# Transformer block: attention and SSM branches, gated merge, mixture of experts

A Trainium2 kernel in Tile, and a series of changes to it. Each change is traced through the code, then its result is given.

The kernel normalises the input, projects it, and writes gates, SSM output and most of the attention output to DRAM buffers. Most matrix products run on TensorE as three matmuls over a high and a low half (as in `mm3`), with `split` making the halves on ScalarE and VectorE. Python generators (`gates`, `att_pair`, `early`) are interleaved by `weave`, so projection, attention and branch work share the engines. `early` multiplies the SSM branch by its gate; the merge loop does so for the attention branch and sums the two into the `M` pages that `out_proj` reads; `moe` then streams expert weights through a ring of twelve pages and scatters or accumulates the expert results. Pool slots, released after a tile's last accessor, and the tracked reads and writes of each tile order the whole.

## The inputs

The reference program's inputs, by name, type and shape:

~~~text
x: float32 [1, 1024, 1024]
meta_tokens: float32 [16, 1024]
norm_mix_g: float32 [1, 1024]
w_in: float32 [1, 1024, 4096]
ssm_lambda_re: float32 [1, 32, 64]
ssm_lambda_im: float32 [1, 32, 64]
ssm_log_dt: float32 [1, 32]
ssm_b_re: float32 [1, 32, 64, 16]
ssm_b_im: float32 [1, 32, 64, 16]
ssm_c_re: float32 [1, 32, 16, 64]
ssm_c_im: float32 [1, 32, 16, 64]
ssm_d: float32 [1, 512]
ssm_glu_w: float32 [1, 512, 512]
ssm_glu_b: float32 [1, 512]
w_branch_attn: float32 [1, 512, 1024]
w_branch_ssm: float32 [1, 512, 1024]
w_out: float32 [1, 1024, 1024]
norm_ffn_g: float32 [1, 1024]
router_group_w: float32 [1, 1024, 4]
router_group_b: float32 [1, 4]
router_expert_w: float32 [1, 1024, 32]
router_expert_b: float32 [1, 32]
expert_w1: float32 [1, 32, 1024, 512]
expert_w3: float32 [1, 32, 1024, 512]
expert_w2: float32 [1, 32, 512, 1024]
norm_final_g: float32 [1024]
~~~

## The kernel

This version passes the check below. Parts that the changes do not touch are left out, as marked.

~~~python
import math
from itertools import chain, islice
from contextlib import ExitStack
import numpy as np
import concourse.bass as bass
import concourse.tile as tile
from concourse import mybir
from concourse._compat import with_exitstack
from concourse.masks import make_identity
F32 = mybir.dt.float32
F32R = mybir.dt.float32r
BF = mybir.dt.bfloat16
I32 = mybir.dt.int32
U32 = mybir.dt.uint32
AF = mybir.ActivationFunctionType
OP = mybir.AluOpType
PSUM = bass.MemoryType.PSUM
DRAM = bass.MemoryType.DRAM
D = 1024
S = 1024
NM = 16
L = S + NM
NT = S // 128
KD = D // 128
HD = 64
G = 32
CH = 16
T = 8
NCH = L // T
NE = 32
FF = 512
EPS = 1e-6
BIG = 1.0e30
RN = 12582912.0
OOB = 1 << 24
SSM_STEPS = 24
WA, WB = 20, 28
NS = 0, 0, 0, 0, 1, 0, 0, 1, 0
GA = 12
NG, NL, GT, XB = ((0, 3), (3, 6), (6, 9)), (2, 2, 0), 2, 6
CL = (0, 512), (512, 768), (768, 1024)
SF, MF, GP, GL = 21, 3, (2, 2, 2), 2
MQ = tuple((n, {'m': 6, 'ms': 2}[n]) for n in ('m', 'm', 'ms', 'm'))
MR = 6
CH3 = ((0, 352), (352, 696), (696, 1040))
CHV = ((0, 272), (272, 656), (656, 1040))
CH2 = ((NM, NM + 512), (NM + 512, L))
def _f(ap):
    return ap.bitcast(F32)
def weave(main, fill, n_main, n_fill):
    done = 0
    for k in range(n_main):
        next(main, None)
        while done * n_main < (k + 1) * n_fill:
            next(fill, None)
            done += 1
def drain(*gens):
    for g in gens:
        for _ in g:
            pass
@with_exitstack
def tile_block(ctx, tc, i, out):
    nc = tc.nc
    V, A, P = nc.vector, nc.scalar, nc.gpsimd
    def pool(c, name, bufs=1, side=None, **kw):
        return c.enter_context(tc.tile_pool(name=name, bufs=bufs, side=side, reuse_waits="tile", **kw))
    def bcast(src, n):
        return bass.AP(tensor=src.tensor, offset=src.offset, ap=[[0, 128], [1, n]])
    con = pool(ctx, "con")
    dr = pool(ctx, "dr", space=DRAM)
    ident = con.tile([128, 128], F32, name="ident")
    make_identity(nc, ident)
    u_d = dr.tile([512, T, NCH], F32, name="u_d")
    y_d = dr.tile([512, T, 128], F32, name="y_d")
    attn_d = dr.tile([512, S], F32, name="attn_d")
    s_d = dr.tile([512, S], F32, name="s_d")
    gate_d = dr.tile([2 * D, S], F32, name="gate_d")
    h2_d = dr.tile([S, D], F32, name="h2_d")
    hg_d = dr.tile([S, D], F32, name="hg_d")
    tab_d = dr.tile([1024, NE * 4], I32, name="tab_d")
    ye_d = dr.tile([2 * S, D], F32, name="ye_d")
    def split(h, l, src, heng=None, leng=None):
        a = (A if heng is None else heng).copy(h, src)
        return a.ins, (V if leng is None else leng).tensor_sub(l, src, _f(h)).ins
    def rstd(p, r, ss, part=None):
        n, w = ss.shape
        a = p.tile([128, w], F32, name=f"rs_a{w}")[:n]
        b = p.tile([128, w], F32, name=f"rs_b{w}")[:n]
        t = p.tile([128, w], I32, name=f"rs_t{w}")[:n]
        V.tensor_scalar(a, ss, 1.0 / D, EPS if part is None else part, op0=OP.mult, op1=OP.add)
        V.tensor_scalar(t, a.bitcast(I32), 1, None, op0=OP.logical_shift_right)
        V.tensor_scalar(r.bitcast(I32), t, -1.0, 1597463007.0, op0=OP.mult, op1=OP.add)
        V.tensor_scalar(a, a, -0.5, None, op0=OP.mult)
        for _ in range(3):
            if w == 1:
                V.scalar_tensor_tensor(b, r, a, r, op0=OP.mult, op1=OP.mult)
            else:
                V.tensor_mul(b, r, r)
                V.tensor_mul(b, b, a)
            q = V.scalar_tensor_tensor(r, b, 1.5, r, op0=OP.add, op1=OP.mult)
        return q.ins
    def scale(other, dst, x, r, g):
        if other:
            A.activation(dst, x, AF.Copy, scale=r)
            P.tensor_mul(dst, dst, g)
        else:
            V.scalar_tensor_tensor(dst, x, r, g, op0=OP.mult, op1=OP.mult)
    def mm3(ps, wh, wl, xh, xl, first, last):
        nc.tensor.matmul(ps, lhsT=wh, rhs=xh, start=first, stop=False)
        nc.tensor.matmul(ps, lhsT=wh, rhs=xl, start=False, stop=False)
        nc.tensor.matmul(ps, lhsT=wl, rhs=xh, start=False, stop=last)
    with ExitStack() as ca:
# ... lines 113 to 115 left out
        def load_w(srcs, pl=wp, bufs=2):
            r = wp.tile([128, 8, 128], F32, name="wr", bufs=2)
            k0 = 0
            for s in srcs:
                n = s.shape[1]
                nc.sync.dma_start(r[:, k0:k0 + n, :], s)
                k0 += n
            h = pl.tile([128, 8, 128], F32R, name="wh", bufs=bufs)
            l = pl.tile([128, 8, 128], F32R, name="wl", bufs=bufs)
            split(h[:, :k0], l[:, :k0], r[:, :k0])
            return h, l
        win = i["w_in"].rearrange("(k p) c -> p k c", p=128)
        gb = con.tile([128, 4], F32, name="glb")
        ei = con.tile([128, 128], I32, name="ei")
        with ExitStack() as cx:
            xp = pool(cx, "xp", side="right")
            xh = xp.tile([128, KD, L], F32R, name="xh")
            xl = xp.tile([128, KD, L], F32R, name="xl")
            gp = pool(cx, "gp", bufs=2, side="right")
            def proj(col, chunks, evac):
                h, l = load_w([win[:, :, col:col + 128]])
                for n0, n1 in chunks:
                    t = ps.tile([128, 512], F32, name="mm", bufs=2)
                    for k in range(KD):
                        mm3(t[:, :n1 - n0], h[:, k, :], l[:, k, :], xh[:, k, n0:n1], xl[:, k, n0:n1], k == 0, k == KD - 1)
                    evac(t, n0, n1)
                    yield
            def gates():
                def weights(m):
                    return load_w([win[:, :, 2048 + m * 128:2176 + m * 128]])
                ws = [weights(m) for m in range(2)]
                yield
                for m in range(16):
# ... lines 149 to 151 left out
                    for n0, n1 in CH2:
                        t = ps.tile([128, 512], F32, name="mm", bufs=2)
                        for k in range(KD):
                            mm3(t, h[:, k, :], l[:, k, :], xh[:, k, n0:n1], xl[:, k, n0:n1], k == 0, k == KD - 1)
                        gt = gp.tile([128, 512], F32, name="gt")
# ... lines 157 to 162 left out
            with ExitStack() as c2:
                par = pool(c2, "par")
                with ExitStack() as c1:
                    p = pool(c1, "n1", bufs=2)
                    g = p.tile([128, D], F32, name="g", bufs=1)
                    def norms(lu, mark):
                        ss = p.tile([128, NT + 1], F32, name="ss", bufs=1)
                        r = p.tile([128, NT + 1], F32, name="rr", bufs=1)
                        z = p.tile([128, 512], BF, name="z", bufs=1)
                        V.memset(z, 0.0)
                        tp = ps.tile([128, 512], F32, name="qk", bufs=2)
# ... lines 174 to 176 left out
                        for g_, (t0, t1) in enumerate(NG):
                            xs = {}
                            for t in range(t0, t1):
                                n = 128 if t else NM
                                x = xs[t] = p.tile([128, D], F32, name="x", bufs=XB)
# ... lines 182 to 184 left out
                                sq = p.tile([128, D], BF, name="sq", bufs=1)
# ... lines 186 to 188 left out
                            for t in chain(range(max(t0, 1), t1), range(t0, 1)):
                                n, c0 = (128, NM + (t - 1) * 128) if t else (NM, 0)
                                xn = p.tile([128, D], F32, name="xn", bufs=2)
                                scale(NS[t], xn[:n], xs[t][:n], r[:n, t:t + 1], g[:n])
                                for hf in range(2):
                                    tp = ps.tile([128, 4, 128], F32, name="tr", bufs=3)
# ... lines 195 to 202 left out
                    def load_u():
                        for b in range(4):
                            U.append(load_w([win[:, :, 1536 + b * 128:1664 + b * 128]], p, UB))
                            ut.append(p.tile([128, T, NCH], F32, name="ut", bufs=4))
                            yield
                    def ssm_in():
                        for n0, n1 in CHV:
                            for b in range(4):
                                t = ps.tile([128, 512], F32, name="mm", bufs=2)
                                for k in range(KD):
                                    mm3(t[:, :n1 - n0], U[b][0][:, k, :], U[b][1][:, k, :], xh[:, k, n0:n1], xl[:, k, n0:n1],
                                        k == 0, k == KD - 1)
                                A.copy(ut[b][:, :, n0 // T:n1 // T], t[:, :n1 - n0].rearrange("p (c t) -> p t c", t=T))
                                if n1 == L:
                                    nc.sync.dma_start(u_d[b * 128:b * 128 + 128], ut[b])
                                yield
                    prep, U, ut, mark = {}, [], [], []
                    UB, PRE = 4, 0
                    lu = load_u()
                    drain(norms(lu, mark))
                    next(gen)
                    sp_ = ssm_prep(tc, par, i, bcast, prep)
                    si = ssm_in()
                    for _ in range(PRE):
                        next(si)
                    with tc.issue_after(mark[-1]):
                        drain(sp_)
                    drain(si)
                with ExitStack() as c1:
                    sm = ssm(tc, pool(c1, "ssm"), ps, ident, u_d, y_d, prep)
                    weave(sm, gen, SSM_STEPS, SF)
                    drain(sm)
            P.memset(ei, OOB)
# ... lines 236 to 240 left out
            st = {}
            with ExitStack() as c6:
                nc.sync.dma_start(gb, i["glu_b"])
                gl = glu(tc, pool(c6, "glu", bufs=2, side="right"), gp, ps, i, load_w, mm3, split, gb, y_d, s_d)
                next(gl)
                drain(islice(gen, MF), att_proj(tc, ap, aq[0], ps, proj, ident, 0, st), gl)
            aq[1] = pool(c3, "aq1", bufs=2)
            for hp in range(3):
                pair = att_pair(tc, ap, ps, ident, hp, st, attn_d)
                fill = chain(att_proj(tc, ap, aq[(hp + 1) % 2], ps, proj, ident, hp + 1, st), islice(gen, GP[hp]))
                weave(pair, fill, 16, 8 + GP[hp])
                drain(fill, pair)
            dst = []
            pair = att_pair(tc, ap, ps, ident, 3, st, attn_d, dst)
            pg = [aq[0].tile([128, n], F32R, name=nm, bufs=2)[:, :S] for n, nm in ((S, "qs"), (L, "kh"), (L, "kl")) for _ in range(2)]
            vp = aq[0].tile([128, 9, 2, 2, HD], F32R, name="V", bufs=1).rearrange("p a b c d -> p (a b c d)")
            pg += [vp[:, n * S:n * S + S] for n in range(2)]
            sh, sl = pg[:4], pg[4:]
            def load_s(src, h, l, k, n=128):
                a = wp.tile([128, 2, 512], F32, name="wr", bufs=2)[:n]
                nc.sync.dma_start(a, src[k * 128:k * 128 + n])
                split(h[k][:n], l[k][:n], a.rearrange("p a b -> p (a b)"))
            def rows():
                for k in range(4):
                    load_s(s_d, sh, sl, k)
                    yield
            fill = chain(rows(), islice(gen, GL))
            weave(pair, fill, 4, GL + 4)
            drain(fill)
        with ExitStack() as c4:
            c5 = ExitStack()
            p = pool(c5, "br", side="right")
            ah, al = ([x[:, k] for k in range(4)] for x in (p.tile([128, 4, S], F32R, name=n) for n in ("ah", "al")))
            p = pool(c5, "gat", side="right", bufs=2)
            wa, wb = (i[n].rearrange("(k p) c -> p k c", p=128) for n in ("w_branch_attn", "w_branch_ssm"))
            def branch(m, q, h, l, h_, l_, name):
                c = slice(q * 512, q * 512 + 512)
                t = ps.tile([128, 512], F32, name=name, bufs=2)
                for k in range(4):
                    mm3(t, h[:, k], l[:, k], h_[k][:, c], l_[k][:, c], k == 0, k == 3)
                return t
            def gate(row, m, q):
                g = p.tile([128, 512], F32, name="ga" if row else "gb")
                d = gate_d[row * D + m * 128:row * D + m * 128 + 128, q * 512:q * 512 + 512]
                nc.sync.dma_start(g, d)
                return g, d
            def early():
                for m in range(KD):
                    if m % 2 == 0:
                        w = load_w([wb[:, :, (m + n) * 128:(m + n) * 128 + 128] for n in range(2)])
                    for q in range(2):
                        g, d = gate(1, m, q)
                        V.tensor_mul(g, g, branch(m, q, *(x[:, m % 2 * 4:m % 2 * 4 + 4] for x in w), sh, sl, "mm"))
                        nc.sync.dma_start(d, g)
                        yield
                    if m < 4:
                        load_s(attn_d, ah, al, m, 128 if m < 3 else 64)
            dst += ah, al
            fill = early()
            weave(pair, fill, 12, 2 * KD)
            drain(pair, fill)
            c3.close()
            con3 = pool(ctx, "con3")
            mp = pool(ctx, "mp")
            M = [[mp.tile([128, 4, 512], F32R, name=n, bufs=b).rearrange("p a (b c) -> p (a b) c", b=2) for _ in range(2)]
                 for n, b in MQ]
            wop = [pool(ctx, "wo0"), None]
            wo = i["w_out"].rearrange("(k p) c -> p k c", p=128)
            W = [None, None]
            def load_wo(hf):
                W[hf] = []
                for q in range(4):
                    if hf:
                        hl = [wop[1].tile([128, 2, 512], F32R, name="w1", bufs=8) for _ in range(2)]
                    else:
                        if q % 2 == 0:
                            pg = [wop[0].tile([128, 4, 512], F32R, name="w", bufs=4) for _ in range(2)]
                        hl = [x[:, q % 2 * 2:q % 2 * 2 + 2] for x in pg]
                    W[hf] += [[x[:, k] for x in hl] for k in range(2)]
                    r = wp.tile([128, 2, 512], F32, name="wr", bufs=2)
                    nc.sync.dma_start(r, wo[:, 2 * q:2 * q + 2, hf * 512:hf * 512 + 512])
                    split(*hl, r)
                    yield
            w0 = load_wo(0)
            def weights(m):
                return load_w([wa[:, :, (m + n) * 128:(m + n) * 128 + 128] for n in range(2)])
            nxt = weights(0)
            for m in range(KD):
                at = m % 2 * 4
                if not at:
                    w, nxt = nxt, weights(m + 2) if m + 2 < KD else None
                for q in range(2):
                    (g_, _), (ga, _) = gate(1, m, q), gate(0, m, q)
                    V.tensor_mul(ga, ga, branch(m, q, *(x[:, at:at + 4] for x in w), ah, al, "mm"))
                    P.tensor_add(ga, ga, g_)
                    for r in range(2):
                        mh, ml = M[2 * q + r]
# ... lines 338 to 344 left out
            rp = pool(ctx, "raw", side="right")
            rt = out_proj(tc, c4, pool, ps, i, ident, M, W, h2_d, hg_d, tab_d, rstd, bcast, con, con3, ei)
    moe(tc, ctx, pool, i, ident, rt, ye_d, tab_d, h2_d, hg_d, split, con, out, rp, mp, *wop, scale)
def ssm_prep(tc, p, i, bcast, out):
    nc = tc.nc
    V, A, P = nc.vector, nc.scalar, nc.gpsimd
    def W(name, shape=(128, G), dt=F32, bufs=1):
        return p.tile(list(shape), dt, name=name, bufs=bufs)
# ... lines 353 to 360 left out
    def rnd(o, x, scale):
        V.tensor_scalar(o, x, scale, RN, op0=OP.mult, op1=OP.add)
        V.tensor_scalar(o, o, -RN, None, op0=OP.add)
# ... lines 364 to 413 left out
    BA, BB = (W(n, (128, G, CH)) for n in ("BA", "BB"))
# ... lines 415 to 439 left out
    def powers(nm, top, r1, i1):
        R, I = W(nm + "r", (128, G, top + 1)), W(nm + "i", (128, G, top + 1))
# ... lines 442 to 488 left out
    def b16(t):
        return t[:, :, None].to_broadcast([128, G, CH])
# ... lines 491 to 500 left out
def ssm(tc, p, ps, ident, u_d, y_d, prep):
    nc = tc.nc
    V, A, P = nc.vector, nc.scalar, nc.gpsimd
    pa, pb, Lr, Li, d8, BA, BB, C1, C2, sg, nsg, dd = (
        prep[n] for n in ("pa", "pb", "Lr", "Li", "d8", "BA", "BB", "C1", "C2", "sg", "nsg", "dd"))
    def W(name, shape=(128, G), dt=F32, bufs=1):
        return p.tile(list(shape), dt, name=name, bufs=bufs)
    N = NCH - 1
# ... lines 509 to 511 left out
    for blk in range(4):
        gs = slice(8 * blk, 8 * blk + 8)
        def bj(t, n):
            return t[:, gs, None, :].to_broadcast([128, 8, n, CH])
        def lj(t, n, rev=False):
            v = t[:, 0:n, gs]
            if rev:
                v = v[:, ::-1, :]
            return v.rearrange("p j g -> p g j")[:, :, :, None].to_broadcast([128, 8, n, CH])
        yield
        RC, RS = (W(n, (128, 8, 9, 16), bufs=2) for n in ("RC", "RS"))
# ... lines 523 to 529 left out
        RC, RS = (x.rearrange("p g a b -> p g (a b)")[:, :, :N] for x in (RC, RS))
# ... lines 531 to 539 left out
        E = W("E", (128, 8, 128), bufs=2)
        for g0 in (0, 4):
            tp = ps.tile([128, 4, 128], F32, name="tr", bufs=3)
# ... lines 543 to 545 left out
        KP = W("KP", (CH, 8, 128))
        for g0 in (0, 4):
            tp = ps.tile([128, 4, 128], F32, name="tr", bufs=3)
# ... lines 549 to 555 left out
        M = Ms[blk % 2]
# ... lines 557 to 559 left out
        U = W("U", (128, 8, NCH), bufs=2)
# ... lines 561 to 565 left out
        for g0, g1 in ((0, 3), (3, 6), (6, 8)):
            bp = ps.tile([128, 3, N], F32, name="qk", bufs=2)
# ... lines 568 to 583 left out
        Y = W("Y", (128, 8, 128), bufs=1)
        for h in range(2):
            yp = ps.tile([128, 512], F32, name="qk", bufs=2).rearrange("p (a b) -> p a b", a=4)
# ... lines 587 to 600 left out
def glu(tc, p, gp, ps, i, load_w, mm3, split, gb, y_d, s_d):
    nc = tc.nc
    V, A, P = nc.vector, nc.scalar, nc.gpsimd
    yh = p.tile([128, 4, S], F32R, name="yh", bufs=1)
    yl = p.tile([128, 4, S], F32R, name="yl", bufs=1)
    yd = y_d.rearrange("f t c -> f (t c)")
    def load(k, q):
        y = p.tile([128, 512], F32, name="y", bufs=2)
        nc.sync.dma_start(y, yd[k * 128:k * 128 + 128, q * 512:q * 512 + 512])
        return y
# ... lines 611 to 616 left out
    for m in range(4):
        h, l = load_w([wg[:, :, m * 128:m * 128 + 128]])
        for q in range(2):
            y = p.tile([128, 512], F32, name="y", bufs=2).rearrange("p (t c) -> p t c", t=T)
            nc.sync.dma_start(y, y_d[m * 128:m * 128 + 128, :, q * 64:q * 64 + 64])
            t = ps.tile([128, 512], F32, name="mm", bufs=2)
# ... lines 623 to 625 left out
            sg = gp.tile([128, 512], F32, name="gt").rearrange("p (c t) -> p c t", t=T)
# ... lines 627 to 630 left out
def att_proj(tc, p, pq, ps, proj, ident, hp, st):
    nc = tc.nc
    V, A, P = nc.vector, nc.scalar, nc.gpsimd
    if True:
        qs = [pq.tile([128, S], F32R, name="qs", bufs=2) for _ in range(2)]
        k1 = [pq.tile([128, L], F32R, name="kh", bufs=2) for _ in range(2)]
        k2 = [pq.tile([128, L], F32R, name="kl", bufs=2) for _ in range(2)]
        def ev_q(t, n0, n1):
            n, m = n1 - n0, n0 - NM
            for e in range(2):
                a, b = slice(64 * e, 64 * e + 64), slice(64 - 64 * e, 128 - 64 * e)
                A.copy(qs[e][a, m:m + n], t[a, :n])
                V.tensor_sub(qs[e][b, m:m + n], t[a, :n], _f(qs[e][a, m:m + n]))
        def ev_k(t, n0, n1):
            n = n1 - n0
            for e in range(2):
                a, b = slice(64 * e, 64 * e + 64), slice(64 - 64 * e, 128 - 64 * e)
                A.copy(k1[e][a, n0:n1], t[a, :n])
                A.copy(k1[e][b, n0:n1], t[a, :n])
                V.tensor_sub(k2[e][a, n0:n1], t[a, :n], _f(k1[e][a, n0:n1]))
                V.tensor_sub(k2[e][b, n0:n1], t[a, :n], _f(k1[e][a, n0:n1]))
        Vt = pq.tile([128, 9, 2, 2, HD], F32R, name="V", bufs=1)
        if hp == 3:
            Vf = _f(Vt).rearrange("p a b c d -> p (a b c d)")[:, :9 * 128].rearrange("p (a b d) -> p a b d", a=9, b=2)
        def ev_v(t, n0, n1):
            vf = p.tile([128, 384], F32, name="vf")
            A.copy(vf[:, :n1 - n0], t[:, :n1 - n0])
            tp = ps.tile([128, 4, 2, HD], F32, name="tr", bufs=3)
# ... lines 659 to 684 left out
def att_pair(tc, p, ps, ident, hp, st, attn_d, dst=None):
    nc = tc.nc
    V, A, P = nc.vector, nc.scalar, nc.gpsimd
    qs, k1, k2, Vt = st[hp]
    if True:
        for e in range(2):
            for j in range(4):
                wts = []
                for qi in (2 * j, 2 * j + 1):
                    W = NM + 128 * (qi + 1)
                    be = p.tile([128, L], F32, name="be", bufs=4)
                    pr = p.tile([128, L], F32, name="pr", bufs=2)
                    nch = (W + 511) // 512
                    step = -(-W // nch // 8) * 8
                    for c0 in range(0, W, step):
                        c1 = min(W, c0 + step)
                        z = ps.tile([128, 512], F32, name="qk", bufs=2)
# ... lines 702 to 714 left out
                po = ps.tile([128, 512], F32, name="pv", bufs=1)[:, :256]
                q1 = 2 * j + 1
                items = [(8, 2)] + [(kt, 2) for kt in range(q1)] + [(q1, 1)]
                for b0 in range(0, len(items), 2):
                    blk = items[b0:b0 + 2]
                    tp = ps.tile([128, 2, 2, 128], F32, name="tr", bufs=3)
                    wh = p.tile([128, 2, 2, 128], F32R, name="wth", bufs=3)
                    wl = p.tile([128, 2, 2, 128], F32R, name="wtl", bufs=3)
# ... lines 723 to 748 left out
                if dst is None or e == 0:
                    ao = p.tile([64, 256], F32, name="ao")
# ... lines 751 to 762 left out
def out_proj(tc, c4, pool, ps, i, ident, M, W, h2_d, hg_d, tab_d, rstd, bcast, con, con3, ei):
    nc = tc.nc
    V, A, P = nc.vector, nc.scalar, nc.gpsimd
    p = pool(c4, "op", bufs=2)
    tri = con.tile([128, 128], BF, name="tri")
    ones = con.tile([128, 128], BF, name="ones")
    V.memset(ones, 1.0)
    P.affine_select(out=tri, in_=ones, pattern=[[1, 128]], base=0, channel_multiplier=-1, compare_op=OP.is_gt, fill=0.0)
    ie = con.tile([128, NE], F32, name="ie")
    P.iota(ie, pattern=[[1, NE]], base=0, channel_multiplier=0, allow_small_or_imprecise_dtypes=True)
    eg = con.tile([128, 4, 8], F32, name="eg")
    P.iota(eg, pattern=[[1, 4], [0, 8]], base=0, channel_multiplier=0, allow_small_or_imprecise_dtypes=True)
    tokf = con.tile([128, NT], F32, name="tokf")
    P.iota(tokf, pattern=[[128, NT]], base=0, channel_multiplier=1, allow_small_or_imprecise_dtypes=True)
    pay = con.tile([128, NT, 2, 4], I32, name="pay")
    P.iota(pay, pattern=[[128, NT], [0, 2], [0, 4]], base=0, channel_multiplier=1)
    rb = con.tile([128, 36], F32, name="rb")
    nc.scalar.dma_start(rb, bcast(i["router_b"], 36))
    lgs = [con.tile([128, 40], F32, name=f"lg{k}") for k in range(2)]
    for lg in lgs:
        P.memset(lg[:, 36:40], -3e38)
    rw = p.tile([128, KD, 36], F32, name="rw", bufs=1)
    nc.scalar.dma_start(rw, i["router_w"].rearrange("(k p) c -> p k c", p=128))
    gc = con.tile([128, KD], F32, name="gc")
    nc.scalar.dma_start(gc, i["norm_ffn_gc"])
    V.tensor_mul(rw, rw, gc[:, :, None].to_broadcast([128, KD, 36]))
    g2 = p.tile([128, D], F32, name="g2", bufs=1)
    nc.scalar.dma_start(g2, bcast(i["norm_ffn_g"], D))
    OH = con.tile([128, NT, NE], BF, name="OH")
    srow = _f(ei)
    P.iota(srow, pattern=[[NE, 128]], base=0, channel_multiplier=0, allow_small_or_imprecise_dtypes=True)
    num = p.tile([128, NT, 2], F32, name="num", bufs=1)
    P.iota(num[:, :, 0:1], pattern=[[0, NT], [0, 1]], base=0, channel_multiplier=1, allow_small_or_imprecise_dtypes=True)
    P.iota(num[:, :, 1:2], pattern=[[128, NT], [0, 1]], base=-2048, channel_multiplier=0, allow_small_or_imprecise_dtypes=True)
    nb = p.tile([128, NT, 2], BF, name="nb", bufs=1)
    V.tensor_copy(nb, num)
    acc = p.tile([128, 1], F32, name="acc", bufs=1)
    V.memset(acc, 2048.0)
    idx = con3.tile([128, 1], I32, name="idx")
    rows = con3.tile([128, NT, 2], I32, name="rows")
    puts, xl = [], []
    for t in range(NT):
        ts = slice(t * 128, t * 128 + 128)
        h2 = p.tile([128, D], F32, name="h2")
        hg = p.tile([128, KD, 128], F32, name="hg", bufs=1)
        xl.append(nc.sync.dma_start(h2, i["x"][ts, :]).ins)
        c = slice(t % 2 * 128, t % 2 * 128 + 128)
        ss = p.tile([128, 3], F32, name="ss")
        r = p.tile([128, 1], F32, name="rs_r")
        sq = p.tile([128, 512], BF, name="sq", bufs=1)
        lp = ps.tile([128, 512], F32, name="pv", bufs=1)
        parts = ((0, 512), (512, 1024)) if t < NT - 1 else CL
        for n, (c0, c1) in enumerate(parts):
            cs, w, hf = slice(c0, c1), c1 - c0, c0 // 512
            wc = slice(c0 - hf * 512, c1 - hf * 512)
            o = ps.tile([128, 512], F32, name="mm", bufs=2)[:, :w]
# ... lines 819 to 827 left out
            tp = ps.tile([128, 4, 128], F32, name="tr", bufs=3)
            hT = p.tile([128, 4, 128], F32, name="hT", bufs=2)
# ... lines 830 to 842 left out
    tab = con.tile([128, NE, 4], I32, name="tab")
    tk = con.tile([128, NE], F32, name="tk")
    lp = ps.tile([128, 512], F32, name="qk", bufs=2)
# ... lines 846 to 850 left out
    ov = con.tile([128, NE], F32, name="ov")
    cum = con.tile([128, NE], F32, name="cum")
    one = con.tile([128, NE], F32, name="one")
    nov = con.tile([128, 1], I32, name="nov")
# ... lines 855 to 861 left out
    def finish(q, x):
        with tc.issue_after(q):
            put()
        read = nc.sync.dma_start(tab, tab_d[0:128].rearrange("p (e w) -> p e w", w=4)).ins
        with tc.issue_after(x):
            V.tensor_copy(tk, tab[:, :, 0])
        return read
    return dict(tab=tab, ov=ov, cum=cum, nov=nov, tk=tk, hold=hold, stored=stored, idx=idx, xl=xl, finish=finish)
def route(nc, tc, p, ps, t, lp, r, rb, lg, ie, eg, tri, ones, OH, tokf, pay, tab_d, puts, srow, nb, acc, idx, di):
    V, A, P = nc.vector, nc.scalar, nc.gpsimd
    X = mybir.AxisListType.X
    def w(name, n, dt=F32):
        return p.tile([128, n], dt, name=name)
# ... lines 875 to 877 left out
    ng, ne = (p.tile([128, 8], U32, name=n, bufs=1) for n in ("ng", "ne"))
# ... lines 879 to 891 left out
    rp = ps.tile([128, 512], F32, name="qk", bufs=2)
# ... lines 893 to 917 left out
    slot = p.tile([128, 128], BF, name="slot", bufs=1)
# ... lines 919 to 924 left out
    def put():
        for k in range(2):
            q = P.indirect_dma_start(out=rows, out_offset=bass.IndirectOffsetOnAxis(ap=di[:, k:k + 1], axis=0),
                                     in_=pay[:, t, k], in_offset=None)
            for other in puts:
                tc.declare_no_dep(q.ins, other, reason="every token and expert has a row of its own")
            puts.append(q.ins)
    return put, hold, mm
def moe(tc, ctx, pool, i, ident, rt, ye_d, tab_d, h2_d, hg_d, split, con, out, rp, mp, wop, wop1, scale):
    nc = tc.nc
    V, A, P = nc.vector, nc.scalar, nc.gpsimd
    tab = rt["tab"]
    IO = bass.IndirectOffsetOnAxis
    XG, YB, LAG = 3, 4, 3
    PS = (1, 3, 5)
    XL = 3, 3, 5, 5, 7, 7
    RING = 12
    HELD = 2
    LAST = 2
    with ExitStack() as c:
        ps = pool(c, "psb", space=PSUM)
        p = pool(c, "ex", bufs=2)
        rowr = [wop1.tile([128, 2, 512], F32R, name="w1", bufs=8) for _ in range(8)]
# ... lines 948 to 950 left out
        ys = lambda e: row[XG + (e - NE + LAST) % YB]
        w13 = [i[w].rearrange("e (q k) f -> e q k f", k=KD) for w in ("w1", "w3")]
        w2 = i["w2"].rearrange("e (q k) f -> e q k f", k=4)
        src = []
        num = {}
        def add(e, j, u):
            num[e, j, u] = len(src)
            if j < 2:
                src.append((w13[j][e, :, u * 4:u * 4 + 4, :], [128, 4, FF]))
            else:
                src.append((w2[e, :, u * 2:u * 2 + 2, :], [128, 2, D]))
        for e in range(-1, NE + 1):
            if e > 0:
# ... lines 964 to 973 left out
        def view(t, shape):
            return t.rearrange("p a b -> p (a b)").rearrange("p (a b) -> p a b", a=shape[1])
        def page(pl, nm, b, shape, r=False):
            t = pl.tile([128, 4, FF], F32R, name=nm, bufs=b)
            return view(t if r else _f(t), shape)
        def ring(n, shape, r=False):
            return page(*((rp, "r", 6) if n % RING < 6 else (mp, "m", MR)), shape, r)
        def load(n):
            if n < len(src) and n not in raws:
                raws[n] = ring(n, src[n][1])
                nc.sync.dma_start(raws[n], src[n][0])
        PAIRS = (mp, "ms", 2), (wop, "w", 4), (wop, "w", 4), (p, "x", 2)
        def unit(*key, later=False):
            n = num[key]
            load(n)
            h, l = units[key] = [page(*PAIRS[len(units) % 4], src[n][1], True) for _ in range(2)]
            A.copy(h, raws[n])
            low = lambda: V.tensor_sub(l, raws[n], _f(h))
            return low if later else low()
        def gather(e):
            if e >= NE - LAST:
                P.memset(xg[e % XG], 0.0)
            q = P.indirect_dma_start(out=xg[e % XG], out_offset=None, in_=hg_d, in_offset=IO(ap=tab[:, e, 0:1] if e else rt["idx"], axis=0),
                                     bounds_check=S - 1, oob_is_err=False)
            first.append(q.ins)
        first = []
        for n in range(6):
            load(n)
        for n in range(6, 12):
            with tc.issue_after(rt["xl"][XL[n - 6]]):
                load(n)
        unit(0, 0, 0)
        with tc.issue_after(rt["hold"]):
            lows = [unit(0, 1, 0, later=True), unit(0, 0, 1, later=True)]
        xh, xl = (p.tile([128, KD, 128], F32R, name=n, bufs=1) for n in ("xh", "xl"))
        xf = p.tile([128, 4, 128], F32, name="xf", bufs=1)
        def turn(x, c0):
            tp = ps.tile([128, 4, 128], F32, name="tr", bufs=2)
            for k in range(4):
                nc.tensor.transpose(tp[:, k], x[:, c0 + k * 128:c0 + k * 128 + 128], ident)
            return tp
        def xt(e, q):
            return turn(xg[e % XG], q * 512)
        def xparts(tp, q):
            return split(xh[:, q * 4:q * 4 + 4], xl[:, q * 4:q * 4 + 4], tp)
        def up(e, w, u):
            h, l = units[e, w, u]
            for k in range(4):
                kk = u * 4 + k
                nc.tensor.matmul(acc[e][w], lhsT=xh[:, kk], rhs=h[:, k], start=(kk == 0), stop=False)
                nc.tensor.matmul(acc[e][w], lhsT=xh[:, kk], rhs=l[:, k], start=False, stop=False)
                nc.tensor.matmul(acc[e][w], lhsT=xl[:, kk], rhs=h[:, k], start=False, stop=(kk == KD - 1))
        def native(e):
            n = num[e, 1, 1]
            load(n)
            for k in range(4):
                nc.tensor.matmul(acc[e][1], lhsT=xf[:, k], rhs=raws[n][:, k], start=False, stop=(k == 3))
        def middle(e):
            s = ys(e)[:, :FF].rearrange("p (k q) -> p k q", k=4)
            a = [x.rearrange("p (q k) -> p k q", k=4) for x in acc.pop(e)]
            r = _f(tab[:, e, 3:4])
            A.activation(s, a[0], AF.Sigmoid, scale=r)
            yield
            for n in range(2):
                V.scalar_tensor_tensor(s, a[n], r, s, op0=OP.mult, op1=OP.mult)
        def down(e, u):
            if u == 0:
                o[:] = [ps.tile([128, 512], F32, name=f"o{n}", bufs=1) for n in range(2)]
            h, l = units[e, 2, u]
            for n in range(2):
                cs = slice(n * 512, n * 512 + 512)
                for k in range(2):
                    kk = u * 2 + k
                    nc.tensor.matmul(o[n], lhsT=hh[:, kk], rhs=h[:, k, cs], start=(kk == 0), stop=False)
                    nc.tensor.matmul(o[n], lhsT=hh[:, kk], rhs=l[:, k, cs], start=False, stop=False)
                    q = nc.tensor.matmul(o[n], lhsT=hl[:, kk], rhs=h[:, k, cs], start=False, stop=(kk == 3))
            done[:] = [q.ins]
        def result(e):
            gate = _f(tab[:, e, 2:3])
            y = ys(e)
            for n in range(2):
                A.activation(y[:, n * 512:n * 512 + 512], o[n], AF.Copy, scale=gate)
            if e < NE - LAST:
                return scatter(e, y)
            last[e] = [wop1.tile([128, 2, 512], F32R, name="w1", bufs=8).rearrange("p a b -> p (a b)") for _ in range(2)]
            split(*last[e], y)
        def scatter(e, y):
            put = P.indirect_dma_start(out=ye_d, out_offset=IO(ap=tab[:, e, 1:2], axis=0), in_=y, in_offset=None,
                                       bounds_check=2 * S - 1, oob_is_err=False)
            for other in puts:
                tc.declare_no_dep(put.ins, other, reason="every token and expert has a row of its own")
            puts.append(put.ins)
        def places():
            at = ring(len(src), [128, 2, D])
            P.iota(at[:, 0], pattern=[[1, S]], base=0, channel_multiplier=0, allow_small_or_imprecise_dtypes=True)
            hot = ring(len(src) + 1, [128, 2, S], True)
            for n in range(LAST):
                V.tensor_scalar(hot[:, n], at[:, 0], rt["tk"][:, NE - LAST + n:NE - LAST + n + 1], None, op0=OP.is_equal)
            g = at[:, 1]
            nc.sync.dma_start(g[:1], i["norm_final_g"].rearrange("(a d) -> a d", a=1))
            return hot, at
        def tiles(n, d, base):
            b = []
            for t in range(0, NT, 2):
                b.append(ring(n + t // 2, [128, 2, D]))
                for k in range(2):
                    r = base + (t + k) * 128
                    nc.sync.dma_start(b[-1][:, k], d[r:r + 128, :])
            return b
        def overflow(at):
            nov = nc.values_load(rt["nov"][0:1, 0:1], min_val=0, max_val=15)
            more_blocks(tc, c, pool, p, [row[2], row[5], row[6], at[:, 0]], ps, i, ident, rt, nov, hg_d, ye_d, tab_d)
        puts, done, rooted, o, acc, last = [], [], [], [], {}, {}
        gather(0)
        flag = p.tile([128, 2], F32, name="flag", bufs=1)
        with tc.issue_after(first[0]):
            P.memset(flag[:, 0:1], 0.0)
        with tc.issue_after(rt["hold"]):
            go = V.tensor_copy(flag[:, 1:2], flag[:, 0:1]).ins
        with tc.issue_after(go):
            lows[0]()
# ... lines 1095 to 1098 left out
        with tc.issue_after(x[1][1]):
            lows[1]()
        rt["finish"](first[0], x[1][1])
        for n in range(1, XG):
            gather(n)
        for n in range(RING, RING + 2):
            load(n)
        with tc.manual_schedule(engines={mybir.EngineType.PE, mybir.EngineType.Activation, mybir.EngineType.DVE}):
            for e in range(NE):
                more = e + 1 < NE
                acc[e] = [ps.tile([128, 512], F32, name=n, bufs=2) for n in ("a1", "a3")]
# ... lines 1110 to 1112 left out
                if e:
                    unit(e - 1, 2, 0)
                up(e, 1, 0)
                if e:
                    low = unit(e - 1, 2, 1, later=True)
                if more:
                    tp = xt(e + 1, 0)
# ... lines 1120 to 1126 left out
                if more:
                    unit(e + 1, 0, 0)
                up(e, 0, 1)
                if more:
                    tp = xt(e + 1, 1)
                    xparts(tp, 1)
                    unit(e + 1, 1, 0)
                if e + XG < NE:
                    gather(e + XG)
                if e:
                    down(e - 1, 0)
                if more:
                    unit(e + 1, 0, 1)
                native(e)
                mid = middle(e)
# ... lines 1142 to 1147 left out
                if e == 1:
                    zero = ys(3)
                    P.memset(zero, 0.0)
                    with tc.issue_after(first[-1]):
                        for n in range(NE - LAST, NE):
                            scatter(n, zero)
            for n in range(num[NE - 1, 2, 0], len(src)):
                load(n)
            hot, at = places()
            res = tiles(len(src) + 2, h2_d, 0)
        overflow(at)
        th = turn(ys(NE - 1), 0)
        rooted[:] = split(hh, hl, th)
        result(NE - 2)
        for u in range(2):
            unit(NE - 1, 2, u)
        bs = []
        for t in range(0, NT, 2):
            n = len(src) + 6 + t
            bs.append([ring(n + k, [128, 2, D]) if t < 6 else page(mp, "ms", 2, [128, 2, D]) for k in range(2)])
            for k in range(2):
                for b in range(2):
                    r = b * S + (t + k) * 128
                    nc.sync.dma_start(bs[-1][b][:, k], ye_d[r:r + 128, :])
        for u in range(2):
            down(NE - 1, u)
        result(NE - 1)
        gf = at[:, 1]
        one = at[:1, 0, :128]
        V.memset(one, 1.0)
        for n in range(2):
            cs = slice(n * 512, n * 512 + 512)
            o = ps.tile([128, 4, 128], F32, name="tr", bufs=2).rearrange("p a b -> p (a b)")
            with tc.issue_after(done[-1]):
                nc.tensor.matmul(o, lhsT=one, rhs=gf[:1, cs], start=True, stop=True)
            A.copy(gf[:, cs], o)
        eps = p.tile([128, 1], F32, name="eps", bufs=1)
        V.memset(eps, EPS)
        A.activation(eps, eps, AF.Copy)
        with tc.issue_after(rooted[0]):
            A.activation(p.tile([128, 1], F32, name="sqrt", bufs=1), eps, AF.Sqrt)
        pace = []
        for t in range(NT):
            h, h1 = (x[:, t % 2] for x in bs[t // 2])
            h0 = res[t // 2][:, t % 2]
            P.tensor_add(h, h, h0)
            with tc.issue_after(pace[t - LAG]) if t >= LAG else ExitStack():
                for n in range(2):
                    cs = slice(n * 512, n * 512 + 512)
                    nm, b = (("a1", "a3")[n], 2) if t % 3 < 2 else (f"o{n}", 1)
                    o = ps.tile([128, 512], F32, name=nm, bufs=b)
                    for e in range(LAST):
# ... lines 1200 to 1203 left out
            ss, a, r, m = (p.tile([128, 1], F32, name=n) for n in ("ss", "ra", "rr", "rm"))
# ... lines 1205 to 1208 left out
            V.scalar_tensor_tensor(m, r, a, r, op0=OP.mult, op1=OP.mult)
            pace.append(V.scalar_tensor_tensor(r, m, 1.5, r, op0=OP.add, op1=OP.mult).ins)
            scale(t in PS, h, h, r, gf)
            nc.sync.dma_start(out[t * 128:t * 128 + 128, :], h)
def more_blocks(tc, c, pool, pe, big, ps, i, ident, rt, nov, hg_d, ye_d, tab_d):
    nc = tc.nc
    V, A, P = nc.vector, nc.scalar, nc.gpsimd
    IO = bass.IndirectOffsetOnAxis
    with ExitStack() as c:
        p = pool(c, "ov")
        it = pe.tile([128, 1], F32, name="it", bufs=1)
        V.memset(it, 0.0)
        pid = p.tile([128, 1], F32, name="pid")
        P.iota(pid, pattern=[[0, 1]], base=0, channel_multiplier=1, allow_small_or_imprecise_dtypes=True)
        row = p.tile([128, 8], F32, name="row")
        P.iota(row, pattern=[[1, 8]], base=0, channel_multiplier=8, allow_small_or_imprecise_dtypes=True)
        row2 = p.tile([128, 4], F32, name="row2")
        P.iota(row2, pattern=[[1, 4]], base=0, channel_multiplier=4, allow_small_or_imprecise_dtypes=True)
        with tc.For_i(0, nov, 1):
            cm, cn = p.tile([128, NE], F32, name="cm"), p.tile([128, NE], F32, name="cn")
            sc, si = p.tile([128, 24], F32, name="sc"), p.tile([128, 24], I32, name="si")
# ... lines 1230 to 1243 left out
            te = p.tile([128, 4], I32, name="te")
# ... lines 1245 to 1252 left out
            for q in range(2):
                tp = ps.tile([128, 4, 128], F32, name="tr", bufs=2)
# ... lines 1255 to 1257 left out
            o1, o3 = ps.tile([128, FF], F32, name="a1", bufs=2), ps.tile([128, FF], F32, name="a3", bufs=2)
# ... lines 1259 to 1269 left out
            tp = ps.tile([128, 4, 128], F32, name="tr", bufs=2)
# ... lines 1271 to 1274 left out
            o = [ps.tile([128, 512], F32, name=f"o{n}", bufs=1) for n in range(2)]
# ... lines 1276 to 1287 left out
    def cat(a, b, ax=0):
        return np.concatenate([a, b], axis=ax)
# ... lines 1290 to 1316 left out
def kernel(**inputs):
# ... lines 1318 to 1321 left out
    for name, a in _layout(inputs).items():
        a = np.ascontiguousarray(a)
        arrays[f"in_{name}_dram"] = a
        aps[name] = nc.dram_tensor(f"in_{name}_dram", a.shape, mybir.dt.from_np(a.dtype), kind="ExternalInput").ap()
    o = nc.dram_tensor("out_0_dram", (1, S, D), F32, kind="ExternalOutput").ap()
# ... lines 1327 to 1331 left out
~~~

## The check

Each version is built for the chip and then run in the instruction-level simulator with its race detector on. The run must end, and the outputs must be finite and agree with the reference within bounds. A version can fail by a data race (a PSUM bank conflict among them), a semaphore race, a deadlock, NaN or inf, wrong values, a read of memory that it has not written, or a refusal by the build. The simulator fills memory that was never written with NaN and refuses most reads of bytes that still belong to an earlier tile. Tile gives a tile its slot at its first write; tiles of one tag take their slots in the order in which the code first writes them, while other ready work may be reordered; a deadlock over slots is found when the kernel is built.

## Change 1, to the kernel above

~~~diff
--- before.py
+++ after.py
@@ -39,8 +39,9 @@
 GA = 12
 NG, NL, GT, XB = ((0, 3), (3, 6), (6, 9)), (2, 2, 0), 2, 6
 CL = (0, 512), (512, 768), (768, 1024)
-SF, MF, GP, GL = 21, 3, (2, 2, 2), 2
+SF, MF, GP, GL = 21, 3, (2, 2, 0), 4
 MQ = tuple((n, {'m': 6, 'ms': 2}[n]) for n in ('m', 'm', 'ms', 'm'))
+AHEAD = 6
 MR = 6
 CH3 = ((0, 352), (352, 696), (696, 1040))
 CHV = ((0, 272), (272, 656), (656, 1040))
@@ -264,8 +265,8 @@
                 for k in range(4):
                     load_s(s_d, sh, sl, k)
                     yield
-            fill = chain(rows(), islice(gen, GL))
-            weave(pair, fill, 4, GL + 4)
+            fill = chain(islice(gen, GL), rows())
+            weave(pair, fill, 6, GL + 4)
             drain(fill)
         with ExitStack() as c4:
             c5 = ExitStack()
@@ -285,7 +286,7 @@
                 nc.sync.dma_start(g, d)
                 return g, d
             def early():
-                for m in range(KD):
+                for m in range(AHEAD):
                     if m % 2 == 0:
                         w = load_w([wb[:, :, (m + n) * 128:(m + n) * 128 + 128] for n in range(2)])
                     for q in range(2):
@@ -297,7 +298,7 @@
                         load_s(attn_d, ah, al, m, 128 if m < 3 else 64)
             dst += ah, al
             fill = early()
-            weave(pair, fill, 12, 2 * KD)
+            weave(pair, fill, 10, 2 * AHEAD)
             drain(pair, fill)
             c3.close()
             con3 = pool(ctx, "con3")
@@ -1004,7 +1005,7 @@
                 load(n)
         unit(0, 0, 0)
         with tc.issue_after(rt["hold"]):
-            lows = [unit(0, 1, 0, later=True), unit(0, 0, 1, later=True)]
+            unit(0, 1, 0)
         xh, xl = (p.tile([128, KD, 128], F32R, name=n, bufs=1) for n in ("xh", "xl"))
         xf = p.tile([128, 4, 128], F32, name="xf", bufs=1)
         def turn(x, c0):
@@ -1085,25 +1086,18 @@
             more_blocks(tc, c, pool, p, [row[2], row[5], row[6], at[:, 0]], ps, i, ident, rt, nov, hg_d, ye_d, tab_d)
         puts, done, rooted, o, acc, last = [], [], [], [], {}, {}
         gather(0)
-        flag = p.tile([128, 2], F32, name="flag", bufs=1)
-        with tc.issue_after(first[0]):
-            P.memset(flag[:, 0:1], 0.0)
-        with tc.issue_after(rt["hold"]):
-            go = V.tensor_copy(flag[:, 1:2], flag[:, 0:1]).ins
-        with tc.issue_after(go):
-            lows[0]()
         x = [xparts(xt(0, 0), 0), None]
         tp = xt(0, 1)
         x[1] = xparts(tp, 1)
         A.copy(xf, tp)
-        with tc.issue_after(x[1][1]):
-            lows[1]()
         rt["finish"](first[0], x[1][1])
         for n in range(1, XG):
             gather(n)
         for n in range(RING, RING + 2):
             load(n)
         with tc.manual_schedule(engines={mybir.EngineType.PE, mybir.EngineType.Activation, mybir.EngineType.DVE}):
+            with tc.issue_after(rt["hold"]):
+                unit(0, 0, 1)
             for e in range(NE):
                 more = e + 1 < NE
                 acc[e] = [ps.tile([128, 512], F32, name=n, bufs=2) for n in ("a1", "a3")]
~~~

The change regroups the gate and fill pacing, ends `early` after `AHEAD` = 6 row blocks, drops the `flag` ordering, and moves `unit(0, 0, 1)` into the manual schedule. Two things are to be checked: whether every row block that `gate(1, m, q)` reads back from `gate_d` already carries its SSM branch product, and whether `raws` still holds the page of `unit(0, 0, 1)` after `load(RING + 1)`.

`early` fetches a block with `gate(1, m, q)`, multiplies it by its SSM `branch` and stores it back with `nc.sync.dma_start(d, g)`. Under `AHEAD = 6` it covers m = 0 to 5, rows 1024 to 1791 of `gate_d`. The later loop still runs `for m in range(KD)`, so m = 6 and 7 fetch rows 1792 to 2047, which `early` never reached. There `g_` goes from `gate(1, m, q)` into `P.tensor_add(ga, ga, g_)`; the `branch` between them takes `ah` and `al` and scales only `ga`.

For 256 of the 1024 merged channels the sum adds a bare gate in place of gate times branch. The output projection contracts over all eight row blocks, so the error reaches every output column.

`load(12)` and `load(13)` ask for a seventh and an eighth `"r"` page of six. A page is released only after all its readers, so the one that `unit(0, 0, 1)` reads stays until its copy and subtraction end. `raws` holds; the outputs are finite but wrong.

Verdict: it gives wrong values.

Result: the version gave wrong values.

~~~text
output 0 (1, 1024, 1024): relative error 5.283e-01 (under 2e-2 is asked for); farthest at (0, 885, 1001): -10.701041221618652 for 16.424650192260742
~~~

## Change 2, to the kernel above

~~~diff
--- before.py
+++ after.py
@@ -264,8 +264,8 @@
                 for k in range(4):
                     load_s(s_d, sh, sl, k)
                     yield
-            fill = chain(rows(), islice(gen, GL))
-            weave(pair, fill, 4, GL + 4)
+            fill = chain(islice(gen, GL), rows())
+            weave(pair, fill, 6, GL + 4)
             drain(fill)
         with ExitStack() as c4:
             c5 = ExitStack()
@@ -297,7 +297,7 @@
                         load_s(attn_d, ah, al, m, 128 if m < 3 else 64)
             dst += ah, al
             fill = early()
-            weave(pair, fill, 12, 2 * KD)
+            weave(pair, fill, 10, 2 * KD)
             drain(pair, fill)
             c3.close()
             con3 = pool(ctx, "con3")
@@ -1004,7 +1004,7 @@
                 load(n)
         unit(0, 0, 0)
         with tc.issue_after(rt["hold"]):
-            lows = [unit(0, 1, 0, later=True), unit(0, 0, 1, later=True)]
+            unit(0, 1, 0)
         xh, xl = (p.tile([128, KD, 128], F32R, name=n, bufs=1) for n in ("xh", "xl"))
         xf = p.tile([128, 4, 128], F32, name="xf", bufs=1)
         def turn(x, c0):
@@ -1085,25 +1085,18 @@
             more_blocks(tc, c, pool, p, [row[2], row[5], row[6], at[:, 0]], ps, i, ident, rt, nov, hg_d, ye_d, tab_d)
         puts, done, rooted, o, acc, last = [], [], [], [], {}, {}
         gather(0)
-        flag = p.tile([128, 2], F32, name="flag", bufs=1)
-        with tc.issue_after(first[0]):
-            P.memset(flag[:, 0:1], 0.0)
-        with tc.issue_after(rt["hold"]):
-            go = V.tensor_copy(flag[:, 1:2], flag[:, 0:1]).ins
-        with tc.issue_after(go):
-            lows[0]()
         x = [xparts(xt(0, 0), 0), None]
         tp = xt(0, 1)
         x[1] = xparts(tp, 1)
         A.copy(xf, tp)
-        with tc.issue_after(x[1][1]):
-            lows[1]()
         rt["finish"](first[0], x[1][1])
         for n in range(1, XG):
             gather(n)
         for n in range(RING, RING + 2):
             load(n)
         with tc.manual_schedule(engines={mybir.EngineType.PE, mybir.EngineType.Activation, mybir.EngineType.DVE}):
+            with tc.issue_after(rt["hold"]):
+                unit(0, 0, 1)
             for e in range(NE):
                 more = e + 1 < NE
                 acc[e] = [ps.tile([128, 512], F32, name=n, bufs=2) for n in ("a1", "a3")]
~~~

The change puts the remaining gate steps ahead of `rows()`, repaces two weaves, drops the `flag` ordering, and moves `unit(0, 0, 1)` into the manual schedule. Two things are to be checked: whether `dst` holds `ah` and `al` before `att_pair` first uses it, and whether `raws` still holds the page of `unit(0, 0, 1)` after `load(RING)` and `load(RING + 1)`.

`pair` receives the list `dst` while it is empty. A pair is paced as 16 steps over two `e` and four `j`, so e = 0 has the first eight. `weave(pair, fill, 6, GL + 4)` runs six of them, where `if dst is None or e == 0:` takes the `ao` path. `dst += ah, al` then fills the same list before the next `weave` starts step 7, and e = 1 opens with step 9. The list is full when it is needed. `load_s` for m = 3 is in fill step nine of that `weave`, after pair step 12, so the e = 0 rows of `attn_d` are stored first.

`ring(12)` and `ring(13)` are the seventh and eighth `"r"` pages of six slots. Each waits for an older page, which is released only after all its readers; for the page of `unit(0, 0, 1)` these include its `A.copy` and `V.tensor_sub`. Those reads need nothing that the two loads bring, so `raws` holds and no circle forms.

`unit(0, 0, 1)` is still the third key, takes `PAIRS[2]` and precedes `up(0, 0, 1)`. The `flag` lines only paced VectorE: `V.tensor_sub(l, raws[n], _f(h))` is ordered by its own reads. Every value stays the same.

Verdict: it passes the check.

Result: the version passed the check.

## Change 3, to the kernel above

~~~diff
--- before.py
+++ after.py
@@ -1096,14 +1096,13 @@
         tp = xt(0, 1)
         x[1] = xparts(tp, 1)
         A.copy(xf, tp)
-        with tc.issue_after(x[1][1]):
-            lows[1]()
         rt["finish"](first[0], x[1][1])
         for n in range(1, XG):
             gather(n)
         for n in range(RING, RING + 2):
             load(n)
         with tc.manual_schedule(engines={mybir.EngineType.PE, mybir.EngineType.Activation, mybir.EngineType.DVE}):
+            unit(0, 0, 1)
             for e in range(NE):
                 more = e + 1 < NE
                 acc[e] = [ps.tile([128, 512], F32, name=n, bufs=2) for n in ("a1", "a3")]
@@ -1164,7 +1163,7 @@
         bs = []
         for t in range(0, NT, 2):
             n = len(src) + 6 + t
-            bs.append([ring(n + k, [128, 2, D]) if t < 6 else page(mp, "ms", 2, [128, 2, D]) for k in range(2)])
+            bs.append([ring(n + k, [128, 2, D]) if t < 6 else page(p, "x", 2, [128, 2, D]) for k in range(2)])
             for k in range(2):
                 for b in range(2):
                     r = b * S + (t + k) * 128
~~~

The change replaces the deferred `lows[1]()` with a second `unit(0, 0, 1)` call in the manual schedule, and takes the last `bs` pages from tag `"x"`. Two things are to be checked: whether `up(0, 0, 1)` can read its pair before `unit(1, 0, 0)` needs those slots, and whether the last `bs` loads can get `"x"` slots only after `down(NE - 1, u)` has finished with them.

`lows` has already entered key (0, 0, 1), with `h` in a `"w"` page; its `l` is never written and takes no slot. The second call finds `len(units)` at 3, takes `PAIRS[3]`, which is `(p, "x", 2)`, and rebinds the key to a pair with both halves written. The key is replaced, so `unit(1, 0, 0)` also finds 3 and needs the same two slots. Its `A.copy` waits for `up(0, 0, 1)`, which runs on TensorE and takes as operands `xh`, `xl` and the pair, all written earlier. It runs and frees the slots.

Before the last two calls there are 3 + 31 × 3 + 31 × 2 = 158 keys. `unit(NE - 1, 2, 0)` therefore takes index 158, a `"w"` pair, and `unit(NE - 1, 2, 1)` index 159, both `"x"` slots. `down(NE - 1, 1)` reads them last. The t = 6 pages of `bs` need exactly two `"x"` slots, so their loads wait for that `down`. It uses `hh`, `hl`, the units and `o`, nothing of `bs`, so it completes, and the loads follow before the final loop reads them.

Verdict: it passes the check.

Result: the version passed the check.

## Change 4, on top of change 2

~~~diff
--- before.py
+++ after.py
@@ -39,8 +39,9 @@
 GA = 12
 NG, NL, GT, XB = ((0, 3), (3, 6), (6, 9)), (2, 2, 0), 2, 6
 CL = (0, 512), (512, 768), (768, 1024)
-SF, MF, GP, GL = 21, 3, (2, 2, 2), 2
+SF, MF, GP, GL = 21, 3, (2, 2, 0), 4
 MQ = tuple((n, {'m': 6, 'ms': 2}[n]) for n in ('m', 'm', 'ms', 'm'))
+AHEAD = 6
 MR = 6
 CH3 = ((0, 352), (352, 696), (696, 1040))
 CHV = ((0, 272), (272, 656), (656, 1040))
@@ -297,7 +298,7 @@
                         load_s(attn_d, ah, al, m, 128 if m < 3 else 64)
             dst += ah, al
             fill = early()
-            weave(pair, fill, 10, 2 * KD)
+            weave(pair, fill, 10, 2 * AHEAD)
             drain(pair, fill)
             c3.close()
             con3 = pool(ctx, "con3")
@@ -323,14 +324,23 @@
                     yield
             w0 = load_wo(0)
             def weights(m):
-                return load_w([wa[:, :, (m + n) * 128:(m + n) * 128 + 128] for n in range(2)])
+                if m >= AHEAD:
+                    return load_w([x[:, :, m * 128:m * 128 + 128] for x in (wb, wa)])
+                if m % 2 == 0:
+                    return load_w([wa[:, :, (m + n) * 128:(m + n) * 128 + 128] for n in range(2)])
             nxt = weights(0)
             for m in range(KD):
-                at = m % 2 * 4
-                if not at:
-                    w, nxt = nxt, weights(m + 2) if m + 2 < KD else None
+                w = nxt or w
+                nxt = weights(m + 1) if m + 1 < KD else None
+                if m >= AHEAD:
+                    at = 4
+                    T2 = [branch(m, q, *(x[:, :4] for x in w), sh, sl, "qk") for q in range(2)]
+                else:
+                    at = m % 2 * 4
                 for q in range(2):
                     (g_, _), (ga, _) = gate(1, m, q), gate(0, m, q)
+                    if m >= AHEAD:
+                        V.tensor_mul(g_, g_, T2[q])
                     V.tensor_mul(ga, ga, branch(m, q, *(x[:, at:at + 4] for x in w), ah, al, "mm"))
                     P.tensor_add(ga, ga, g_)
                     for r in range(2):
~~~

The change ends `early` after `AHEAD` blocks, computes the last two SSM branches in the later loop with weights loaded there, and shifts two gate steps later. Two things are to be checked: whether `sh` and `sl` still own their bytes when `branch` reads them after `c3.close()`, and whether each `w` pair keeps its `"wh"` and `"wl"` slots until its last `branch` under the new `weights(m + 1)` prefetch.

`pg` takes `sh` and `sl` from `aq[0]`, whose bytes `c3.close()` gives back. In the version it starts from, their last reader was `early`, before the close; now it is `T2` at m = 7. The pages of `mp` and `wo0` that lie on those bytes wait for it. The bytes stay owned, and the `M` pages on them are blocked at m = 0.

Two `"wh"` and two `"wl"` slots serve pairs 0, 2, 4, 6 and 7. `weights(4)` follows pair 0, last read at m = 1; `weights(6)` follows pair 2, last read at m = 3; `weights(7)` follows pair 4, last read at m = 5. Each pair keeps its slots.

Blocked `M` pages leave the m = 0 sums in both `"gb"` slots. The products of m = 1 wait for `"gb"`, so its tiles hold both `"ga"` and both `"mm"` slots. Then m = 2 and 3 have no `"mm"` tile, `weights(6)` gets no slots, and `T2` never reads `sh`. Raw tiles of `load_wo` hold the `"wr"` slots likewise, waiting for `wo0`. Nothing can move.

Verdict: it deadlocks.

Result: the version deadlocked.

~~~text
DeadlockException: Deadlock detected!
Tile gb_6734 (needed by I-6735, InstDMACopy from kernel.py::286) is waiting for a slot of tag 'gb' (without tag= or offset=, a tile's tag is its name) of pool 'gat' (bufs=2); all of that tag's slots are held by gb_6681, gb_6704.
Tile ga_6778 (needed by I-6779, InstDMACopy from kernel.py::286) is waiting for a slot of tag 'ga' (without tag= or offset=, a tile's tag is its name) of pool 'gat' (bufs=2); all of that tag's slots are held by ga_6732, ga_6755.
Tile mm_6782 (needed by I-6783, InstMatmult from kernel.py::110) is waiting for a slot of tag 'mm' (without tag= or offset=, a tile's tag is its name) of pool 'ps' (bufs=2); all of that tag's slots are held by mm_6736, mm_6759.
[cut]
~~~
